# A change to a kernel

A Trainium2 kernel in Tile. Each change is traced through the code before it is run; then its result is given, and at the end why.

## The inputs

From the reference program:

~~~python
D_MODEL = 2048
BATCH = 1
SEQ = 256
DEPTH = 1
DEC_BATCH = 8
DEC_SEQ = 4
PAST_LEN = 2048
PAGE_SIZE = 128
POOL_WINDOWS = (2, 4, 8, 16)
N_POOL_GROUPS = len(POOL_WINDOWS)
POOL_GROUP = D_MODEL // 16
POOL_WIDTH = N_POOL_GROUPS * POOL_GROUP
POOL_BUF = max(POOL_WINDOWS) - 1
CONV_WIDTH = D_MODEL // 2
CONV_K = 3
CONV_BUF = CONV_K - 1
CHUNK = 128
N_SGU_GROUPS = 4
SGU_GROUP = D_MODEL // 16
SGU_WIDTH = N_SGU_GROUPS * SGU_GROUP
N_BRANCH = 3
D_FF = 4 * D_MODEL
N_MOD = 6
EPS = 1e-6
OFF_POOL = 0
OFF_CONV = OFF_POOL + POOL_WIDTH
OFF_SGU = OFF_CONV + 3 * CONV_WIDTH
OFF_GATE = OFF_SGU + 2 * SGU_WIDTH
N_IN = OFF_GATE + N_BRANCH * D_MODEL
kernel_name = "hybrid_pool_conv_sgu_decoder_step"
_drawn_inputs = setup_inputs
def setup_inputs(seed: int = 0) -> dict:
    key = jax.random.key(seed)
    ks = jax.random.split(key, 24)
    f32 = jnp.float32
    nrm = lambda k, shape, s: jax.random.normal(k, shape, f32) * s
    return {
        "x_prompt": nrm(ks[0], (BATCH, SEQ, D_MODEL), 1.0),
        "x_sample": nrm(ks[1], (DEC_BATCH, DEC_SEQ, D_MODEL), 1.0),
        "state_pool": nrm(ks[2], (DEPTH, DEC_BATCH, POOL_BUF, POOL_WIDTH), 1.0),
        "state_conv": nrm(ks[3], (DEPTH, DEC_BATCH, CONV_BUF, CONV_WIDTH), 1.0),
        "c_prompt": nrm(ks[4], (BATCH, D_MODEL), 1.0),
        "c_sample": nrm(ks[5], (DEC_BATCH, D_MODEL), 1.0),
        "norm1": 1.0 + nrm(ks[6], (DEPTH, D_MODEL), 0.05),
        "norm2": 1.0 + nrm(ks[7], (DEPTH, D_MODEL), 0.05),
        "w_ada": nrm(ks[8], (DEPTH, D_MODEL, N_MOD * D_MODEL), 0.5 * D_MODEL ** -0.5),
        "b_ada": nrm(ks[9], (DEPTH, N_MOD * D_MODEL), 0.02),
        "w_in": nrm(ks[10], (DEPTH, D_MODEL, N_IN), D_MODEL ** -0.5),
        "w_pool_grp": nrm(ks[11], (DEPTH, N_POOL_GROUPS, POOL_GROUP, POOL_GROUP), POOL_GROUP ** -0.5),
        "pool_scale": 1.0 + nrm(ks[12], (DEPTH, POOL_WIDTH), 0.1),
        "w_conv": nrm(ks[13], (DEPTH, CONV_K, CONV_WIDTH), CONV_K ** -0.5),
        "sgu_norm": 1.0 + nrm(ks[14], (DEPTH, SGU_WIDTH), 0.05),
        "w_sgu": nrm(ks[15], (DEPTH, N_SGU_GROUPS, CHUNK, CHUNK), CHUNK ** -0.5),
        "b_sgu": 1.0 + nrm(ks[16], (DEPTH, N_SGU_GROUPS, CHUNK), 0.1),
        "w_br_pool": nrm(ks[17], (DEPTH, POOL_WIDTH, D_MODEL), POOL_WIDTH ** -0.5),
        "w_br_conv": nrm(ks[18], (DEPTH, CONV_WIDTH, D_MODEL), CONV_WIDTH ** -0.5),
        "w_br_sgu": nrm(ks[19], (DEPTH, SGU_WIDTH, D_MODEL), SGU_WIDTH ** -0.5),
        "w_out": nrm(ks[20], (DEPTH, D_MODEL, D_MODEL), D_MODEL ** -0.5),
        "w_ff1": nrm(ks[21], (DEPTH, D_MODEL, D_FF), D_MODEL ** -0.5),
        "w_ff2": nrm(ks[22], (DEPTH, D_FF, D_MODEL), D_FF ** -0.5),
        "final_norm": 1.0 + nrm(ks[23], (D_MODEL,), 0.05),
    }
def setup_inputs(seed=0):
    import zlib
    import numpy as np
    out = dict(_drawn_inputs(seed))
    spreads = {}
    factors = {'pool_scale': 3.845, 'b_sgu': 4.886, 'norm2': 3.189}
    for name, (base, spread) in spreads.items():
        noise = np.random.default_rng([zlib.crc32(name.encode()), seed]).standard_normal(out[name].shape)
        drawn = base * np.exp(spread * noise) if base else spread * noise
        out[name] = __import__('jax').numpy.asarray(drawn.astype(out[name].dtype))
    for name, factor in factors.items():
        out[name] = (out[name] * factor).astype(out[name].dtype)
    return out
~~~

## The kernel

This version passes the check below.

~~~python
from contextlib import ExitStack
import concourse.bass as bass
import concourse.tile as tile
from concourse import mybir
from concourse.masks import make_identity
from concourse._compat import with_exitstack
F32 = mybir.dt.float32
F32R = mybir.dt.float32r
AF = mybir.ActivationFunctionType
ALU = mybir.AluOpType
AX = mybir.AxisListType
P = 128
D = 2048
KT = D // P
TP = 256
NS = 8
TS = 4
T = TP + NS * TS
NSEQ = NS + 1
TU = T + NSEQ + 1
EPS = 1e-6
OFF_P, OFF_XC, OFF_BC, OFF_CC, OFF_U, OFF_V, OFF_G = 0, 512, 1536, 2560, 3584, 4096, 4608
SQRT_2_PI = 0.7978845608028654
RAW = 9
LOOK_SPLIT = 3
@with_exitstack
def decoder_step(ctx: ExitStack, tc: tile.TileContext, A: dict, O: dict):
    nc = tc.nc
    V, S, G, PE = nc.vector, nc.scalar, nc.gpsimd, nc.tensor
    const = ctx.enter_context(tc.tile_pool(name="const", bufs=1))
    rawp = ctx.enter_context(tc.tile_pool(name="rawp", bufs=RAW))
    whp = ctx.enter_context(tc.tile_pool(name="whp", bufs=4))
    wlp = ctx.enter_context(tc.tile_pool(name="wlp", bufs=4))
    actp = ctx.enter_context(tc.tile_pool(name="actp", bufs=16))
    gp = ctx.enter_context(tc.tile_pool(name="gp", bufs=11))
    sp = ctx.enter_context(tc.tile_pool(name="sp", bufs=2))
    psA = ctx.enter_context(tc.tile_pool(name="psA", bufs=6, space=bass.MemoryType.PSUM))
    psB = ctx.enter_context(tc.tile_pool(name="psB", bufs=2, space=bass.MemoryType.PSUM))
    def raw(shape=(P, 2, 512)):
        return rawp.tile(list(shape), F32, tag="raw", name="raw")
    def gtile(shape=(P, 4, T)):
        return gp.tile(list(shape), F32, tag="g", name="g")
    def atile(dt=F32R, shape=(P, 4, TU)):
        return actp.tile(list(shape), dt, tag="act", name="act")
    def bankA():
        return psA.tile([P, 512], F32, tag="acc", name="acc")
    def bankB():
        return psB.tile([P, 512], F32, tag="misc", name="misc")
    cc = gtile((P, 2, 256))
    c72 = cc[0:72, 0, :]
    nc.sync.dma_start(out=c72[0:8, :], in_=A["c_prompt"].rearrange("o (i f) -> (o i) f", f=256))
    nc.sync.dma_start(out=c72[8:72, :], in_=A["c_sample"].rearrange("n (i f) -> (n i) f", f=256))
    xs = []
    for tt, (src, rows) in enumerate(((A["x_prompt"][0, 0:128, :], 128), (A["x_prompt"][0, 128:256, :], 128),
                                      (A["x_sample"].rearrange("n t d -> (n t) d"), 32))):
        halves = []
        for hf in range(2):
            t_ = atile(F32, (P, 1024))
            nc.sync.dma_start(out=t_[:rows], in_=src[:, hf * 1024:(hf + 1) * 1024])
            halves.append(t_)
        xs.append((halves, rows))
    vecs = gtile((P, 2, P))
    vecA = vecs[:, 0, :]
    G.dma_start(out=vecA[0:96], in_=A["b_ada"].rearrange("o (r f) -> (o r) f", f=P))
    G.dma_start(out=vecA[96:112], in_=A["norm1"].rearrange("o (r f) -> (o r) f", f=P))
    G.dma_start(out=vecA[112:128], in_=A["norm2"].rearrange("o (r f) -> (o r) f", f=P))
    NB = 44
    vecB = vecs[0:NB, 1, :]
    G.dma_start(out=vecB[0:4], in_=A["pool_scale"].rearrange("o (r f) -> (o r) f", f=P))
    G.dma_start(out=vecB[4:28], in_=A["w_conv"].rearrange("o k (r f) -> (o k r) f", f=P))
    G.dma_start(out=vecB[28:44], in_=A["final_norm"].rearrange("(r f) -> r f", f=P))
    ident = const.tile([P, P], F32, name="ident")
    make_identity(nc, ident)
    ones = const.tile([P, P], F32, name="ones")
    V.memset(ones, 1.0)
    th = cc[0:72, 1, :]
    S.activation(out=th, in_=c72, func=AF.Tanh, scale=0.5)
    V.scalar_tensor_tensor(out=th, in0=th, scalar=1.0, in1=c72, op0=ALU.add, op1=ALU.mult)
    V.tensor_scalar_mul(th, th, 0.5)
    cT = const.tile([P, KT, 32], F32, name="cT")
    V.memset(cT, 0.0)
    cps = bankB()
    for hf in range(2):
        PE.transpose(out=cps[:, hf * 72:hf * 72 + 72], in_=th[:, hf * P:(hf + 1) * P], identity=ident[:72, :72])
    V.tensor_copy(out=cT.rearrange("p (i h) s -> p h i s", h=2)[:, :, :, 0:NSEQ],
                  in_=cps[:, 0:144].rearrange("p (h s i) -> p h i s", h=2, i=8))
    vT = const.tile([P, P + NB], F32, name="vT")
    def prep_vec():
        vps = bankB()
        PE.transpose(out=vps[:, 0:P], in_=vecA, identity=ident)
        PE.transpose(out=vps[:, P:P + NB], in_=vecB, identity=ident[:NB, :NB])
        V.tensor_copy(out=vT, in_=vps[:, 0:P + NB])
    bT, n1T, n2T = vT[:, 0:96], vT[:, 96:112], vT[:, 112:128]
    psT, wcT, fnT = vT[:, 128:132], vT[:, 132:156], vT[:, 156:172]
    H = [None] * 4
    st = {}
    mod = const.tile([P, 6, KT, NSEQ], F32, name="mod")
    def mod_rows(m, k0, n):
        dst = mod[:, m, k0:k0 + n, :]
        V.tensor_tensor(out=dst, in0=dst, in1=bT[:, m * 16 + k0:m * 16 + k0 + n].unsqueeze(2).broadcast_to([P, n, NSEQ]),
                        op=ALU.add)
        if m in (1, 4):
            nT = n1T if m == 1 else n2T
            V.scalar_tensor_tensor(out=dst, in0=dst, scalar=1.0,
                                   in1=nT[:, k0:k0 + n].unsqueeze(2).broadcast_to([P, n, NSEQ]),
                                   op0=ALU.add, op1=ALU.mult)
    class AdaFirst:
        early, fenced = False, -1
        def __init__(self, st, t0, nt, steps):
            self.st, self.t0, self.nt, self.steps = st, t0, nt, steps
            self.nk = 8 // nt
            self.nraw = 2 * len(steps)
        def load(self):
            self.w = {}
            for i in self.steps:
                for m in range(2):
                    w = raw((P, self.nk, self.nt * P))
                    c0 = m * D + self.t0 * P
                    r0 = i * self.nk * P
                    nc.sync.dma_start(out=w, in_=A["w_ada"][0, r0:r0 + self.nk * P, c0:c0 + self.nt * P]
                                      .rearrange("(t p) n -> p t n", p=P))
                    self.w[i, m] = w
        def split(self):
            pass
        def mm(self):
            if self.steps[0] == 0:
                self.st["acc"] = bankB()
            acc = self.st["acc"][:, 0:self.nt * P]
            for s in self.steps:
                for i in range(self.nk):
                    kt = s * self.nk + i
                    for m in range(2):
                        j = 2 * m + i % 2
                        PE.matmul(out=acc[32 * j:32 * j + 32, :], lhsT=cT[:, kt, :], rhs=self.w[s, m][:, i, :],
                                  start=kt < 2, stop=kt >= KT - 2)
            if (self.steps[-1] + 1) * self.nk == KT:
                with tc.high_priority():
                    ev = sp.tile([P, 512], F32, tag="ev", name="ev", bufs=1)
                    S.copy(out=ev[:, 0:self.nt * P], in_=acc)
                    self.finish(ev)
            return []
        def finish(self, ev):
            t0, nt = self.t0, self.nt
            tp = bankB()
            for b in range(nt):
                PE.transpose(out=tp[:, b * P:(b + 1) * P], in_=ev[:, b * P:(b + 1) * P], identity=ident)
            tv = tp[:, 0:nt * P].rearrange("p (b m k s) -> p m b s k", b=nt, m=2, k=2)
            for m in range(2):
                V.tensor_reduce(out=mod[:, m, t0:t0 + nt, :], in_=tv[:, m, :, 0:NSEQ, :], axis=AX.X, op=ALU.add)
                mod_rows(m, t0, nt)
            q, b0 = t0 // 4, t0 % 4
            if H[q] is None:
                H[q] = (atile(), atile())
            st["fence"] = modulated(H[q], X[q], st["bc1"], q, 1, 0, b0, nt)
    def ada_first(t0, nt, per=2):
        s_ = {}
        return [AdaFirst(s_, t0, nt, list(range(i, i + per))) for i in range(0, 2 * nt, per)]
    class Ada:
        early, fenced = False, -1
        def __init__(self, st, m, kts):
            self.st, self.m, self.kts = st, m, kts
            self.nraw = 2 * len(kts)
        def load(self):
            self.w = {}
            for kt in self.kts:
                for hf in range(2):
                    w = raw((P, 1024))
                    c0 = self.m * D + hf * 1024
                    nc.sync.dma_start(out=w, in_=A["w_ada"][0, kt * P:(kt + 1) * P, c0:c0 + 1024])
                    self.w[kt, hf] = w
        def split(self):
            pass
        def mm(self):
            if self.kts[0] == 0:
                self.st["acc"] = bankB()
            acc = self.st["acc"]
            for kt in self.kts:
                for j in range(4):
                    PE.matmul(out=acc[32 * j:32 * j + 32, :], lhsT=cT[:, kt, :],
                              rhs=self.w[kt, j // 2][:, (j % 2) * 512:(j % 2 + 1) * 512],
                              start=kt == 0, stop=kt == KT - 1)
            if self.kts[-1] == KT - 1:
                ev = sp.tile([P, 512], F32, tag="ev", name="ev", bufs=1)
                S.copy(out=ev, in_=acc)
                return [(2, lambda: self.finish(ev))]
            return []
        def finish(self, ev):
            tp = bankB()
            for b in range(4):
                PE.transpose(out=tp[:, b * P:(b + 1) * P], in_=ev[:, b * P:(b + 1) * P], identity=ident)
            m = self.m
            V.tensor_copy(out=mod[:, m, :, :].rearrange("p (q b) s -> p q b s", b=4),
                          in_=tp.rearrange("p (b q s) -> p q b s", b=4, q=4)[:, :, :, 0:NSEQ])
            mod_rows(m, 0, KT)
    class Piece:
        nraw, early, fenced = 1, True, -1
        def __init__(self, st, src, k0, n0, kts, rhs, first, last, done, width=T):
            self.st, self.src, self.k0, self.n0, self.width = st, src, k0, n0, width
            self.kts, self.rhs, self.first, self.last, self.done = kts, rhs, first, last, done
            self.later, self.before, self.block, self.after = False, [], None, lambda: ()
        def load(self):
            self.w = raw()
            nc.sync.dma_start(out=self.w, in_=self.src[self.k0:self.k0 + 256, self.n0:self.n0 + 512]
                              .rearrange("(t p) n -> p t n", p=P))
        def split(self):
            self.wh = whp.tile([P, 2, 512], F32R, tag="wh", name="wh")
            self.wl = wlp.tile([P, 2, 512], F32R, tag="wl", name="wl")
            with ExitStack() as order:
                for ins in self.after():
                    order.enter_context(tc.issue_after(ins))
                S.copy(out=self.wh, in_=self.w)
                V.tensor_sub(out=self.wl, in0=self.w, in1=self.wh.bitcast(F32))
        def products(self, b):
            acc = self.st["acc"][b][:, 0:self.width]
            bs = slice(b * P, (b + 1) * P)
            for i, kt in enumerate(self.kts):
                xh, xl = self.rhs(kt)
                f, l = self.first and i == 0, self.last and i == 1
                PE.matmul(out=acc, lhsT=self.wh[:, i, bs], rhs=xh, start=f, stop=False)
                PE.matmul(out=acc, lhsT=self.wh[:, i, bs], rhs=xl, start=False, stop=False)
                PE.matmul(out=acc, lhsT=self.wl[:, i, bs], rhs=xh, start=False, stop=l)
        def mm(self):
            if self.first:
                self.st["acc"] = [bankA() for _ in range(4)]
            if self.later:
                return []
            for b in range(4):
                for p in self.before + [self]:
                    p.products(b)
                if self.block:
                    self.block(b, self.st["acc"][b][:, 0:self.width])
            if self.last:
                return self.done([a[:, 0:self.width] for a in self.st["acc"]]) or []
            return []
    def group(src, n0, kts, rhs, done, krow0=0, width=T):
        st = {}
        np_ = len(kts) // 2
        return [Piece(st, src, krow0 + i * 256, n0, kts[2 * i:2 * i + 2], rhs, i == 0, i == np_ - 1, done, width)
                for i in range(np_)]
    def chunked(src, n0, rhs, done, chunks):
        part = {}
        last = len(chunks) - 1
        def gather(c):
            def fn(ps):
                if c == 0:
                    part["t"] = atile(F32, (P, 4, T))
                t = part["t"]
                for b in range(4):
                    if c == 0:
                        S.copy(out=t[:, b, :], in_=ps[b])
                    else:
                        V.tensor_add(out=t[:, b, :], in0=ps[b], in1=t[:, b, :])
                if c == last:
                    return done([t[:, b, :] for b in range(4)], t)
            return fn
        return [group(src, n0, list(range(t0, t0 + nt)), rhs, gather(c), krow0=t0 * P)
                for c, (t0, nt) in enumerate(chunks)]
    class Call:
        nraw, early, fenced = 0, False, -1
        def __init__(self, fn, load=None):
            self.fn, self.ld = fn, load
        def load(self):
            if self.ld:
                self.ld()
        def split(self):
            pass
        def mm(self):
            return self.fn() or []
    def drive(items):
        pend = []
        nl = ns = held = 0
        for i, it in enumerate(items):
            while ns < min(len(items), i + LOOK_SPLIT):
                if items[ns].fenced > i:
                    break
                if nl == ns:
                    held += items[nl].nraw
                    items[nl].load()
                    nl += 1
                items[ns].split()
                if items[ns].early:
                    held -= items[ns].nraw
                ns += 1
                while nl < len(items) and held + items[nl].nraw <= RAW:
                    held += items[nl].nraw
                    items[nl].load()
                    nl += 1
            for h in it.mm():
                pend.append([h[0] + 1, h[1]])
            if not it.early:
                held -= it.nraw
            again = True
            for h in pend:
                h[0] -= 1
            while again:
                again = False
                for h in list(pend):
                    if h[0] <= 0:
                        pend.remove(h)
                        for n in h[1]() or []:
                            pend.append([n[0], n[1]])
                        again = True
        while pend:
            h = min(pend, key=lambda z: z[0])
            pend.remove(h)
            for n in h[1]() or []:
                pend.append([n[0] + h[0], n[1]])
    def split_into(hi, lo, src, scale=None):
        if scale is None:
            S.copy(out=hi, in_=src)
            V.tensor_sub(out=lo, in0=src, in1=hi.bitcast(F32))
        else:
            S.mul(out=hi, in_=src, mul=scale)
            V.scalar_tensor_tensor(out=lo, in0=src, scalar=scale, in1=hi.bitcast(F32),
                                   op0=ALU.mult, op1=ALU.subtract)
    def split_act(src, scale=None):
        hi, lo = atile(), atile()
        split_into(hi[:, :, 0:T], lo[:, :, 0:T], src, scale)
        return hi, lo
    def rstd_of(out, parts, n, name):
        v = sp.tile([P, out.shape[1]], F32, tag=name + "v", name=name + "v", bufs=1)
        t = sp.tile([P, out.shape[1]], F32, tag=name + "t", name=name + "t", bufs=1)
        V.memset(v, 1.0)
        for rows, c0, c1, src in parts:
            V.tensor_scalar(out=v[:rows, c0:c1], in0=src, scalar1=1.0 / n, scalar2=EPS, op0=ALU.mult, op1=ALU.add)
        S.activation(out=t, in_=v, func=AF.Sqrt)
        V.reciprocal(out=out, in_=t)
        V.scalar_tensor_tensor(out=t, in0=out, scalar=-0.5, in1=out, op0=ALU.mult, op1=ALU.mult)
        V.tensor_mul(out=t, in0=t, in1=v)
        V.scalar_tensor_tensor(out=out, in0=t, scalar=1.5, in1=out, op0=ALU.add, op1=ALU.mult)
    TILES = ((0, 128), (128, 128), (256, 32))
    def bcast_rstd(rstd, bank):
        ps = bank()
        for t_, (c0, n) in enumerate(TILES):
            dg = sp.tile([P, P], F32, tag="diag", name="diag")
            V.tensor_scalar_mul(dg[:n, :n], ident[:n, :n], rstd[:n, t_:t_ + 1])
            PE.matmul(out=ps[:, c0:c0 + n], lhsT=ones[:n, :], rhs=dg[:n, :n], start=True, stop=True)
        bc = sp.tile([P, T], F32, tag="rbc", name="rbc", bufs=1)
        S.copy(out=bc, in_=ps[:, 0:T])
        return bc
    def modulated(dst, x, bc, q, ms, mh, b0=0, n=4):
        hi, lo = dst[0][:, b0:b0 + n, 0:T], dst[1][:, b0:b0 + n, 0:T]
        t, x = gtile()[:, 0:n, :], x[:, b0:b0 + n, :]
        k0 = 4 * q + b0
        def per_seq(m):
            return mod[:, m, k0:k0 + n, 1:NSEQ].unsqueeze(3).broadcast_to([P, n, NS, TS])
        for b in range(n):
            V.scalar_tensor_tensor(out=t[:, b, 0:TP], in0=x[:, b, 0:TP], scalar=mod[:, ms, k0 + b, 0:1],
                                   in1=bc[:, 0:TP], op0=ALU.mult, op1=ALU.mult)
        ts_ = t[:, :, TP:T]
        V.tensor_tensor(out=ts_, in0=x[:, :, TP:T], in1=bc[:, TP:T].unsqueeze(1).broadcast_to([P, n, NS * TS]),
                        op=ALU.mult)
        t4 = ts_.rearrange("p b (n i) -> p b n i", i=TS)
        V.tensor_tensor(out=t4, in0=t4, in1=per_seq(ms), op=ALU.mult)
        V.tensor_tensor(out=t4, in0=t4, in1=per_seq(mh), op=ALU.add)
        for b in range(n):
            S.activation(out=hi[:, b, 0:TP], in_=t[:, b, 0:TP], func=AF.Identity, bias=mod[:, mh, k0 + b, 0:1])
        after_act = S.copy(out=hi[:, :, TP:T], in_=ts_)
        for b in range(n):
            V.scalar_tensor_tensor(out=lo[:, b, 0:TP], in0=t[:, b, 0:TP], scalar=mod[:, mh, k0 + b, 0:1],
                                   in1=hi[:, b, 0:TP].bitcast(F32), op0=ALU.add, op1=ALU.subtract)
        after_vec = V.tensor_sub(out=lo[:, :, TP:T], in0=ts_, in1=hi[:, :, TP:T].bitcast(F32))
        return after_act.ins, after_vec.ins
    def residual(x, q, b, ps, mg, eng=None):
        kt = 4 * q + b
        V.scalar_tensor_tensor(out=x[:, b, 0:TP], in0=ps[:, 0:TP], scalar=mod[:, mg, kt, 0:1],
                               in1=x[:, b, 0:TP], op0=ALU.mult, op1=ALU.add)
        t = sp.tile([P, NS * TS], F32, tag="rt", name="rt", bufs=2)
        V.tensor_tensor(out=t.rearrange("p (n i) -> p n i", i=TS), in0=ps[:, TP:T].rearrange("p (n i) -> p n i", i=TS),
                        in1=mod[:, mg, kt, 1:NSEQ].unsqueeze(2).broadcast_to([P, NS, TS]), op=ALU.mult)
        (eng or G).tensor_add(out=x[:, b, TP:T], in0=x[:, b, TP:T], in1=t)
    X = [gtile() for _ in range(4)]
    def prep_x():
        junk = gtile((P, 1024))
        ssx = const.tile([P, 3, 2], F32, name="ssx")
        V.memset(ssx, 1.0)
        for tt, (halves, rows) in enumerate(xs):
            for hf in range(2):
                S.activation(out=junk[:rows], in_=halves[hf][:rows], func=AF.Square,
                             accum_out=ssx[:rows, tt, hf:hf + 1])
        for b in range(KT):
            acc = bankA()
            for tt, (halves, rows) in enumerate(xs):
                PE.transpose(out=acc[:, tt * P:tt * P + rows],
                             in_=halves[b // 8][:rows, (b % 8) * P:(b % 8 + 1) * P], identity=ident[:rows, :rows])
            (V.tensor_copy if b % 2 else S.copy)(out=X[b // 4][:, b % 4, :], in_=acc[:, 0:T])
        ss1 = const.tile([P, 3], F32, name="ss1")
        V.tensor_reduce(out=ss1, in_=ssx, axis=AX.X, op=ALU.add)
        r1 = const.tile([P, 3], F32, name="r1")
        rstd_of(r1, [(P, 0, 3, ss1)], D, "n1")
        st["bc1"] = bcast_rstd(r1, bankA)
    def rhs_of(parts, width=T):
        def rhs(kt):
            hi, lo = parts[kt // 4]
            return hi[:, kt % 4, 0:width], lo[:, kt % 4, 0:width]
        return rhs
    wgp = const.tile([P, 4, P], F32, name="wgp")
    sgn = const.tile([P, 512], F32, name="sgn")
    bsg = const.tile([P, 4, P], F32, name="bsg")
    sgT = const.tile([P, 4, P], F32, name="sgT")
    bd = const.tile([32, 4, 32], F32, name="bd")
    rc = const.tile([P, 15], F32, name="rc")
    spT = const.tile([P, 4, 120], F32, name="spT")
    scT = const.tile([P, 8, 16], F32, name="scT")
    def load_consts():
        wsg = st["wsg"] = gtile((P, 4, P))
        nc.sync.dma_start(out=wsg, in_=A["w_sgu"][0].rearrange("g i j -> i g j"))
        st["stp"] = gtile((P, 512))
        nc.sync.dma_start(out=st["stp"][0:120], in_=A["state_pool"][0].rearrange("n k f -> (n k) f"))
        st["stc"] = gtile((P, 1024))
        nc.sync.dma_start(out=st["stc"][0:16], in_=A["state_conv"][0].rearrange("n k f -> (n k) f"))
        nc.sync.dma_start(out=sgn, in_=A["sgu_norm"].broadcast_to([P, 512]))
        nc.sync.dma_start(out=wgp, in_=A["w_pool_grp"][0].rearrange("g c d -> c g d"))
        nc.sync.dma_start(out=bsg.rearrange("p g i -> p (g i)"),
                    in_=A["b_sgu"].rearrange("o g i -> o (g i)").broadcast_to([P, 512]))
    def mask_consts():
        wsg = st["wsg"]
        G.affine_select(out=wsg, in_=wsg, compare_op=ALU.is_ge, fill=0.0, base=0, pattern=[[0, 4], [-1, P]],
                        channel_multiplier=1)
        G.memset(bd, 0.0)
        for t_ in range(15):
            G.memset(rc[:, t_:t_ + 1], 1.0 / (t_ + 1))
        nc.sync.dma_start(out=O["new_pool_sample"][0, :, 0:11, :], in_=A["state_pool"][0, :, 4:15, :])
    def prep_sgu():
        tp = bankB()
        for g in range(4):
            PE.transpose(out=tp[:, g * P:(g + 1) * P], in_=st["wsg"][:, g, :], identity=ident)
        V.tensor_copy(out=sgT.rearrange("p g i -> p (g i)"), in_=tp)
        for n in range(NS):
            G.dma_start(out=bd[4 * n:4 * n + 4, :, 4 * n:4 * n + 4], in_=sgT[0:4, :, 0:4])
    def prep_states():
        stp, stc = st["stp"], st["stc"]
        tp = bankB()
        for g in range(4):
            PE.transpose(out=tp[:, g * 120:(g + 1) * 120], in_=stp[0:120, g * P:(g + 1) * P], identity=ident[:120, :120])
        V.tensor_copy(out=spT.rearrange("p g r -> p (g r)"), in_=tp[:, 0:480])
        tp = bankB()
        for b in range(8):
            PE.transpose(out=tp[:, b * 16:(b + 1) * 16], in_=stc[0:16, b * P:(b + 1) * P], identity=ident[:16, :16])
        V.tensor_copy(out=scT.rearrange("p g r -> p (g r)"), in_=tp[:, 0:128])
    rhs_h = rhs_of(H)
    w_in = A["w_in"][0]
    K16 = list(range(KT))
    BR = [None] * 4
    def gelu2(v):
        t = gtile()
        S.activation(out=t, in_=v, func=AF.Square)
        V.tensor_scalar(out=t, in0=t, scalar1=0.044715, scalar2=1.0, op0=ALU.mult, op1=ALU.add)
        V.tensor_mul(out=t, in0=t, in1=v)
        S.activation(out=t, in_=t, func=AF.Tanh, scale=SQRT_2_PI)
        V.scalar_tensor_tensor(out=v, in0=t, scalar=1.0, in1=v, op0=ALU.add, op1=ALU.mult)
        return v
    def done_v(ps, t):
        st["gv"] = gelu2(t)
        return [(4, v_norm)]
    def v_norm():
        ss = const.tile([P, 3], F32, name="ssv")
        V.memset(ss, 1.0)
        rv = const.tile([P, 3], F32, name="rv")
        st["vt"] = [gtile((P, 512)), gtile((P, 512)), gtile((P, 512))]
        junk = gtile((P, 512))
        for tt, (c0, n) in enumerate(TILES):
            tp = bankB()
            for b in range(4):
                PE.transpose(out=tp[:n, b * P:(b + 1) * P], in_=st["gv"][:, b, c0:c0 + n], identity=ident)
            vt = st["vt"][tt]
            V.tensor_copy(out=vt[:n], in_=tp[:n])
            S.activation(out=junk[:n], in_=vt[:n], func=AF.Square, scale=0.5, accum_out=ss[:n, tt:tt + 1])
        rstd_of(rv, [(P, 0, 3, ss)], 512, "nv")
        V.tensor_scalar_mul(rv, rv, 0.5)
        for tt, (c0, n) in enumerate(TILES):
            vt = st["vt"][tt]
            V.scalar_tensor_tensor(out=vt[:n], in0=vt[:n], scalar=rv[:n, tt:tt + 1], in1=sgn[:n],
                                   op0=ALU.mult, op1=ALU.mult)
        G.dma_start(out=O["new_v_prompt"][0, 0], in_=st["vt"][1])
        G.dma_start(out=O["new_v_sample"][0].rearrange("n t f -> (n t) f"), in_=st["vt"][2][0:32])
        return [(3, spatial)]
    def spatial():
        sg = gtile()
        st["sg"] = sg
        vt = st["vt"]
        for g in range(4):
            gs = slice(g * P, (g + 1) * P)
            ps = bankB()
            for k in range(2):
                PE.matmul(out=ps[:, k * P:(k + 1) * P], lhsT=vt[k][:, gs], rhs=sgT[:, g, :], start=True, stop=True)
            PE.matmul(out=ps[:, TP:T], lhsT=vt[2][0:32, gs], rhs=bd[:, g, :], start=True, stop=True)
            V.tensor_tensor(out=sg[:, g, 0:TP].rearrange("p (k i) -> p k i", k=2),
                            in0=ps[:, 0:TP].rearrange("p (k i) -> p k i", k=2),
                            in1=bsg[:, g, :].unsqueeze(1).broadcast_to([P, 2, P]), op=ALU.add)
            V.tensor_tensor(out=sg[:, g, TP:T].rearrange("p (n i) -> p n i", i=TS),
                            in0=ps[:, TP:T].rearrange("p (n i) -> p n i", i=TS),
                            in1=bsg[:, g, 0:TS].unsqueeze(1).broadcast_to([P, NS, TS]), op=ALU.add)
    def done_u(ps, t):
        gu = gelu2(t)
        V.scalar_tensor_tensor(out=gu, in0=gu, scalar=0.5, in1=st["sg"], op0=ALU.mult, op1=ALU.mult)
        BR[3] = split_act(gu)
    WP = 15 + TP + NS * 19
    def done_p(ps, _):
        fs, ws = [], []
        for h in range(2):
            f = gtile((P, 2, WP))
            V.memset(f[:, :, 0:15], 0.0)
            for i in range(2):
                g = 2 * h + i
                S.copy(out=f[:, i, 15:15 + TP], in_=ps[g][:, 0:TP])
                fsam = f[:, i, 15 + TP:WP].rearrange("p (n k) -> p n k", k=19)
                S.copy(out=fsam[:, :, 15:19], in_=ps[g][:, TP:T].rearrange("p (n i) -> p n i", i=TS))
                G.tensor_copy(out=fsam[:, :, 0:15], in_=spT[:, g, :].rearrange("p (n k) -> p n k", k=15))
            fs.append(f)
        tail = gtile((P, 4, 47))
        for g in range(4):
            f = fs[g // 2][:, g % 2, :]
            G.tensor_copy(out=tail[:, g, 0:15], in_=f[:, TP:TP + 15])
            G.tensor_copy(out=tail[:, g, 15:47].rearrange("p (n i) -> p n i", i=TS),
                          in_=f[:, 15 + TP:WP].rearrange("p (n k) -> p n k", k=19)[:, :, 15:19])
        lad = gtile((P, 2, WP))
        for g in range(4):
            f = fs[g // 2][:, g % 2, :]
            if g % 2 == 0:
                ws.append(gtile((P, 2, WP)))
            cur, off = f, 0
            for s in range(g + 1):
                sh = 1 << s
                nxt = ws[g // 2][:, g % 2, :] if s == g else lad[:, s % 2, :]
                off += sh
                G.tensor_add(out=nxt[:, off:WP], in0=cur[:, off:WP], in1=cur[:, off - sh:WP - sh])
                cur = nxt
        st["ptail"], st["pf"], st["pw"] = tail, fs, ws
        return [(6, pool_diff)]
    def pool_diff():
        d = gtile()
        st["pd"] = d
        for g in range(4):
            f, cur = st["pf"][g // 2][:, g % 2, :], st["pw"][g // 2][:, g % 2, :]
            w = 2 << g
            V.scalar_tensor_tensor(out=d[:, g, 0:TP], in0=cur[:, 15:15 + TP], scalar=1.0 / w, in1=f[:, 15:15 + TP],
                                   op0=ALU.mult, op1=ALU.subtract)
            m = sp.tile([P, 15], F32, tag="edge", name="edge")
            V.tensor_mul(out=m[:, 0:w - 1], in0=cur[:, 15:15 + w - 1], in1=rc[:, 0:w - 1])
            V.tensor_sub(out=d[:, g, 0:w - 1], in0=m[:, 0:w - 1], in1=f[:, 15:15 + w - 1])
            sv = cur[:, 15 + TP:WP].rearrange("p (n k) -> p n k", k=19)[:, :, 15:19]
            fv = f[:, 15 + TP:WP].rearrange("p (n k) -> p n k", k=19)[:, :, 15:19]
            V.scalar_tensor_tensor(out=d[:, g, TP:T].rearrange("p (n i) -> p n i", i=TS), in0=sv, scalar=1.0 / w,
                                   in1=fv, op0=ALU.mult, op1=ALU.subtract)
        return [(2, pool_mm)]
    def pool_mm():
        y = gtile()
        for g in range(4):
            ps = bankB()
            PE.matmul(out=ps[:, 0:T], lhsT=wgp[:, g, :], rhs=st["pd"][:, g, :], start=True, stop=True)
            V.tensor_scalar_mul(y[:, g, :], ps[:, 0:T], psT[:, g:g + 1])
        BR[0] = split_act(y)
        tp = bankB()
        for g in range(4):
            PE.transpose(out=tp[0:47, g * P:(g + 1) * P], in_=st["ptail"][:, g, :], identity=ident)
        o = gtile((P, 512))
        S.copy(out=o[0:47], in_=tp[0:47])
        G.dma_start(out=O["new_pool_prompt"][0, 0], in_=o[0:15])
        for n in range(NS):
            G.dma_start(out=O["new_pool_sample"][0, n, 11:15, :], in_=o[15 + 4 * n:19 + 4 * n])
    WC = 2 + TP + NS * 6
    def done_xc(ps, t):
        st["xc"] = t
    def done_cc(h):
        def done(ps, _):
            z = gtile((P, 4, WC))
            zs = z[:, :, 2 + TP:WC].rearrange("p b (n k) -> p b n k", k=6)
            V.memset(z[:, :, 0:2], 0.0)
            for b in range(4):
                G.tensor_copy(out=zs[:, b, :, 0:2], in_=scT[:, 4 * h + b, :].rearrange("p (n k) -> p n k", k=2))
                V.tensor_mul(out=z[:, b, 2:2 + TP], in0=ps[b][:, 0:TP], in1=st["xc"][:, b, 0:TP])
                V.tensor_mul(out=zs[:, b, :, 2:6], in0=ps[b][:, TP:T].rearrange("p (n i) -> p n i", i=TS),
                             in1=st["xc"][:, b, TP:T].rearrange("p (n i) -> p n i", i=TS))
            cv = gtile((P, 4, WC))
            L = WC - 2
            for b in range(4):
                wk = [wcT[:, k * 8 + 4 * h + b:k * 8 + 4 * h + b + 1] for k in range(3)]
                S.mul(out=cv[:, b, 0:L], in_=z[:, b, 0:L], mul=wk[0])
                V.scalar_tensor_tensor(out=cv[:, b, 0:L], in0=z[:, b, 1:1 + L], scalar=wk[1], in1=cv[:, b, 0:L],
                                       op0=ALU.mult, op1=ALU.add)
                V.scalar_tensor_tensor(out=cv[:, b, 0:L], in0=z[:, b, 2:2 + L], scalar=wk[2], in1=cv[:, b, 0:L],
                                       op0=ALU.mult, op1=ALU.add)
            st["cv", h] = cv
            zt = sp.tile([P, 4, 18], F32, tag="zt", name="zt", bufs=1)
            G.tensor_copy(out=zt[:, :, 0:2], in_=z[:, :, TP:TP + 2])
            for b in range(4):
                G.tensor_copy(out=zt[:, b, 2:18].rearrange("p (n k) -> p n k", k=2), in_=zs[:, b, :, 4:6])
            return [(4, lambda: conv_tail(h, zt))]
        return done
    def conv_tail(h, zt):
        tp = bankB()
        for b in range(4):
            PE.transpose(out=tp[0:18, b * P:(b + 1) * P], in_=zt[:, b, :], identity=ident)
        o = gtile((P, 512))
        S.copy(out=o[0:18], in_=tp[0:18])
        hs = slice(h * 512, (h + 1) * 512)
        G.dma_start(out=O["new_conv_prompt"][0, 0, :, hs], in_=o[0:2])
        G.dma_start(out=O["new_conv_sample"][0, :, :, hs].rearrange("n k f -> (n k) f"), in_=o[2:18])
    def done_bc(h):
        def done(ps, _=None):
            cv = st["cv", h]
            cs = cv[:, :, TP:WC - 2 + 0].rearrange("p b (n k) -> p b n k", k=6)
            y = gtile()
            for b in range(4):
                V.tensor_mul(out=y[:, b, 0:TP], in0=ps[b][:, 0:TP], in1=cv[:, b, 0:TP])
                V.tensor_mul(out=y[:, b, TP:T].rearrange("p (n i) -> p n i", i=TS),
                             in0=ps[b][:, TP:T].rearrange("p (n i) -> p n i", i=TS), in1=cs[:, b, :, 2:6])
            BR[1 + h] = split_act(y)
        return done
    M = [None] * 4
    MH = [None] * 4
    def done_gate(ps):
        t = gtile()
        for b in range(4):
            S.activation(out=t[:, b, :], in_=ps[b], func=AF.Tanh, scale=0.5)
        st["gate"] = t
    def done_br(j, b3):
        def done(ps):
            t = st["gate"]
            if b3 == 0:
                M[j] = gtile()
            for b in range(4):
                dst = M[j] if b3 == 0 else t
                V.scalar_tensor_tensor(out=dst[:, b, :], in0=t[:, b, :], scalar=1.0, in1=ps[b],
                                       op0=ALU.add, op1=ALU.mult)
            if b3:
                G.tensor_add(out=M[j], in0=M[j], in1=t)
        return done
    def split_merged(q):
        MH[q] = split_act(M[q], 0.5)
    sq_acc = const.tile([P, T], F32, name="sq_acc")
    def add_squares(q):
        sq = gtile()
        S.activation(out=sq, in_=X[q], func=AF.Square)
        G.tensor_add(out=sq[:, 0:2, :], in0=sq[:, 0:2, :], in1=sq[:, 2:4, :])
        if q == 0:
            G.tensor_add(out=sq_acc, in0=sq[:, 0, :], in1=sq[:, 1, :])
        else:
            G.tensor_add(out=sq[:, 0, :], in0=sq[:, 0, :], in1=sq[:, 1, :])
            G.tensor_add(out=sq_acc, in0=sq_acc, in1=sq[:, 0, :])
    def done_out(q):
        def done(ps):
            for b in range(4):
                residual(X[q], q, b, ps[b], 2)
            scaled(q)
            add_squares(q)
        return done
    def sum_squares(name, more=None):
        ps = bankB()
        for t_, (c0, n) in enumerate(TILES):
            PE.matmul(out=ps[:n, t_:t_ + 1], lhsT=sq_acc[:, c0:c0 + n], rhs=ones[:, 0:1], start=True, stop=more is None)
            if more is not None:
                PE.matmul(out=ps[:n, t_:t_ + 1], lhsT=more[:, c0:c0 + n], rhs=ones[:, 0:1], start=False, stop=True)
        r = const.tile([P, 3], F32, name=name + "r")
        rstd_of(r, [(P, 0, 2, ps[:, 0:2]), (32, 2, 3, ps[0:32, 2:3])], D, name)
        return r
    H2 = [None] * 4
    U = [None] * 4
    def scaled(q):
        t = gtile((P, 4, TU))
        for b in range(4):
            V.tensor_scalar_mul(t[:, b, 0:TP], X[q][:, b, 0:TP], mod[:, 4, 4 * q + b, 0:1])
        V.tensor_tensor(out=t[:, :, TP:T].rearrange("p b (n i) -> p b n i", i=TS),
                        in0=X[q][:, :, TP:T].rearrange("p b (n i) -> p b n i", i=TS),
                        in1=mod[:, 4, 4 * q:4 * q + 4, 1:NSEQ].unsqueeze(3).broadcast_to([P, 4, NS, TS]), op=ALU.mult)
        G.tensor_copy(out=t[:, :, T:T + NSEQ], in_=mod[:, 3, 4 * q:4 * q + 4, :])
        G.memset(t[:, :, T + NSEQ:TU], 0.0)
        U[q] = (atile(), atile())
        split_into(U[q][0], U[q][1], t)
    def norm2_a():
        st["r2"] = sum_squares("n2")
    def norm2_b():
        st["bc2"] = bcast_rstd(st["r2"], bankB)
    def norm2_c(q):
        def fn():
            H2[q] = (atile(), atile())
            modulated(H2[q], X[q], st["bc2"], q, 4, 3)
        return fn
    F = [None] * 4
    R = [None] * 2
    def done_ff1(i):
        def done(ps):
            r = gtile()
            for b in range(4):
                S.activation(out=r[:, b, :], in_=ps[b], func=AF.Relu)
            V.tensor_mul(out=r, in0=r, in1=r)
            F[i] = split_act(r)
        return done
    def done_ff1_scaled(i):
        def done(ps):
            r = gtile()
            sh = sp.tile([P, 4, NSEQ], F32, tag="shc", name="shc", bufs=1)
            for b in range(4):
                V.tensor_mul(out=r[:, b, :], in0=ps[b][:, 0:T], in1=st["bc2"])
                V.tensor_copy(out=sh[:, b, :], in_=ps[b][:, T:T + NSEQ])
            rs = r[:, :, TP:T].rearrange("p b (n i) -> p b n i", i=TS)
            V.tensor_tensor(out=rs, in0=rs, in1=sh[:, :, 1:NSEQ].unsqueeze(3).broadcast_to([P, 4, NS, TS]), op=ALU.add)
            for b in range(4):
                S.activation(out=r[:, b, 0:TP], in_=r[:, b, 0:TP], func=AF.Relu, bias=sh[:, b, 0:1])
            S.activation(out=r[:, :, TP:T], in_=r[:, :, TP:T], func=AF.Relu)
            V.tensor_mul(out=r, in0=r, in1=r)
            R[i] = r
        return done
    def split_scaled():
        for i in range(2):
            F[i] = split_act(R[i])
    Y = [[None] * 2 for _ in range(3)]
    def done_ff2(q4, j):
        def done(ps):
            for b in range(4):
                residual(X[j], j, b, ps[b], 5)
            if q4 < 3:
                return
            add_squares(j)
            xf = gtile()
            for b in range(4):
                S.mul(out=xf[:, b, :], in_=X[j][:, b, :], mul=fnT[:, 4 * j + b:4 * j + b + 1])
            def out_t():
                for t_, (c0, n) in enumerate(TILES):
                    tp = bankB()
                    for b in range(4):
                        PE.transpose(out=tp[:n, b * P:(b + 1) * P], in_=xf[:, b, c0:c0 + n], identity=ident)
                    if j % 2 == 0:
                        Y[t_][j // 2] = atile(F32, (P, 1024))
                    (V.tensor_copy if t_ % 2 else S.copy)(out=Y[t_][j // 2][:n, (j % 2) * 512:(j % 2 + 1) * 512],
                                                          in_=tp[:n])
            return [(3, out_t)]
        return done
    def last_group(pieces):
        o = {}
        def transposes(b):
            for t_, (c0, n) in enumerate(TILES):
                PE.transpose(out=o["tp"][t_][:n, b * P:(b + 1) * P], in_=o["xf"][:, b, c0:c0 + n], identity=ident)
        def block(b, ps):
            if b == 0:
                o["tp"] = [bankA(), bankA(), bankB()]
                o["xf"], o["sq"] = gtile(), gtile()
            else:
                transposes(b - 1)
            x = X[3][:, b, :]
            residual(X[3], 3, b, ps, 5, V if b == 3 else G)
            S.activation(out=o["sq"][:, b, :], in_=x, func=AF.Square)
            if b < 3:
                G.tensor_add(out=sq_acc, in0=sq_acc, in1=o["sq"][:, b, :])
                S.mul(out=o["xf"][:, b, :], in_=x, mul=fnT[:, 12 + b:13 + b])
            else:
                V.tensor_scalar_mul(o["xf"][:, b, :], x, fnT[:, 12 + b:13 + b])
        def done(ps):
            r = sum_squares("n3", o["sq"][:, 3, :])
            transposes(3)
            dst = (O["y_prompt"][0, 0:128, :], O["y_prompt"][0, 128:256, :],
                   O["y_sample"].rearrange("n t d -> (n t) d"))
            def store(t_, hf):
                nc.sync.dma_start(out=dst[t_][:, hf * 1024:(hf + 1) * 1024], in_=Y[t_][hf][:TILES[t_][1]])
            def scale(eng, t_, hf, c0=0, src=None):
                n = TILES[t_][1]
                y = Y[t_][hf][:n, c0:c0 + 512] if hf else Y[t_][hf][:n]
                eng.tensor_scalar_mul(y, y if src is None else src[:n], r[:n, t_:t_ + 1])
            class ActMul:
                @staticmethod
                def tensor_scalar_mul(out, in_, m):
                    S.mul(out=out, in_=in_, mul=m)
            scale(V, 0, 0)
            store(0, 0)
            scale(ActMul, 1, 0)
            store(1, 0)
            for e, t_ in ((V, 0), (ActMul, 1), (V, 2)):
                scale(e, t_, 1, 512, o["tp"][t_])
                scale(e, t_, 1)
                store(t_, 1)
            scale(V, 2, 0)
            store(2, 0)
        for p in pieces[4:7]:
            p.later = True
        pieces[7].before, pieces[7].block, pieces[7].done = pieces[4:7], block, done
        return pieces
    def interleave(main, extra, tail):
        out, n, done = [], len(main) - tail, 0
        for i, x in enumerate(main):
            while done < len(extra) and done * n <= i * len(extra):
                out.append(extra[done])
                done += 1
            out.append(x)
        return out + extra[done:]
    chunks = [(0, 2), (2, 2), (4, 2), (6, 2), (8, 4), (12, 4)]
    first = [(OFF_V, done_v), (OFF_XC, done_xc), (OFF_CC, done_cc(0)), (OFF_BC, done_bc(0)), (OFF_U, done_u),
             (OFF_P, done_p), (OFF_XC + 512, done_xc), (OFF_CC + 512, done_cc(1))]
    first = [chunked(w_in, n0, rhs_h, dn, chunks) for n0, dn in first]
    a0 = ada_first(*chunks[0], per=1)
    fill = []
    for m in (2, 3, 4, 5):
        s_ = {}
        fill += [Ada(s_, m, [kt, kt + 1]) for kt in range(0, KT, 2)]
    items = [Call(prep_x)] + a0[0:2] + [Call(prep_vec)] + a0[2:]
    for c in range(len(chunks)):
        ps_ = [x for g_ in first for x in g_[c]]
        ex = ada_first(*chunks[c + 1]) if c + 1 < len(chunks) else fill[0:4]
        mix = interleave(ps_, ex, 2)
        if c == 3:
            mix = mix[:4] + [Call(mask_consts, load_consts)] + mix[4:]
        if c == 4:
            mix = mix[:4] + [Call(prep_states)] + mix[4:8] + [Call(prep_sgu)] + mix[8:]
        items += mix
    main = []
    main += group(w_in, OFF_BC + 512, K16, rhs_h, done_bc(1))
    brw = (A["w_br_pool"][0], A["w_br_conv"][0], A["w_br_sgu"][0])
    brk = ([0, 1, 2, 3], list(range(4, 12)), list(range(12, 16)))
    rhs_br = rhs_of(BR)
    for j in range(4):
        for b3 in range(3):
            main += group(w_in, OFF_G + b3 * D + j * 512, K16, rhs_h, done_gate)
            if j == 3 and b3 == 2:
                main.append(Call(lambda: [split_merged(q) for q in range(3)] and None))
            main += group(brw[b3], j * 512, brk[b3], rhs_br, done_br(j, b3))
    main.append(Call(lambda: split_merged(3)))
    rhs_m = rhs_of(MH)
    for q in range(4):
        main += group(A["w_out"][0], q * 512, K16, rhs_m, done_out(q))
    items += interleave(main[:-27], fill[4:24], 2)
    rhs_u, rhs_h2, rhs_f = rhs_of(U, TU), rhs_of(H2), rhs_of(F)
    w1, w2 = A["w_ff1"][0], A["w_ff2"][0]
    g0 = group(w1, 0, K16, rhs_u, done_ff1_scaled(0), width=TU)
    g1 = group(w1, 512, K16, rhs_u, done_ff1_scaled(1), width=TU)
    g2 = group(w1, 1024, K16, rhs_h2, done_ff1(2))
    g3 = group(w1, 1536, K16, rhs_h2, done_ff1(3))
    mlp = g0[0:3] + [Call(norm2_a)] + g0[3:5] + [Call(norm2_b)] + g0[5:]
    for q in range(4):
        mlp += [g1[2 * q], Call(norm2_c(q)), g1[2 * q + 1]]
    mlp += g2[0:1] + [Call(split_scaled)] + g2[1:] + g3
    items += interleave(main[-27:] + mlp, fill[24:], 4)
    for q4 in range(4):
        if q4:
            for i in range(4):
                items += group(w1, q4 * D + i * 512, K16, rhs_h2, done_ff1(i))
        for j in range(4):
            g_ = group(w2, j * 512, K16, rhs_f, done_ff2(q4, j), krow0=q4 * D)
            items += last_group(g_) if q4 == 3 and j == 3 else g_
    f = max(i for i, it in enumerate(items) if isinstance(it, AdaFirst) and it.t0 == 0)
    for it in [it for it in items if isinstance(it, Piece)][:3]:
        it.fenced, it.after = f + 1, lambda: st["fence"]
    drive(items)
_INS = ["x_prompt", "x_sample", "state_pool", "state_conv", "c_prompt", "c_sample", "norm1", "norm2", "w_ada",
        "b_ada", "w_in", "w_pool_grp", "pool_scale", "w_conv", "sgu_norm", "w_sgu", "b_sgu", "w_br_pool",
        "w_br_conv", "w_br_sgu", "w_out", "w_ff1", "w_ff2", "final_norm"]
_OUTS = [("y_prompt", (1, 256, 2048)), ("y_sample", (8, 4, 2048)), ("new_pool_prompt", (1, 1, 15, 512)),
         ("new_conv_prompt", (1, 1, 2, 1024)), ("new_v_prompt", (1, 1, 128, 512)),
         ("new_pool_sample", (1, 8, 15, 512)), ("new_conv_sample", (1, 8, 2, 1024)),
         ("new_v_sample", (1, 8, 4, 512))]
def kernel(**inputs):
    import numpy as _np
    import concourse.bacc as _bacc
    import concourse.tile as _tile
    from concourse import mybir as _mybir
    from concourse.bass_utils import run_bass_kernel_spmd as _run
    nc = _bacc.Bacc("TRN2", target_bir_lowering=False, num_devices=1, dynamic_dma_scratch_size=4096)
    arrays, ins, outs = {}, {}, {}
    for name in _INS:
        a = _np.ascontiguousarray(inputs[name])
        arrays[f"in_{name}"] = a
        ins[name] = nc.dram_tensor(f"in_{name}", a.shape, _mybir.dt.from_np(a.dtype), kind="ExternalInput").ap()
    for name, shape in _OUTS:
        outs[name] = nc.dram_tensor(f"out_{name}", shape, _mybir.dt.float32, kind="ExternalOutput").ap()
    with _tile.TileContext(nc) as tc:
        decoder_step(tc, ins, outs)
    r = _run(nc, [arrays], core_ids=[0])
    return tuple(r.results[0][f"out_{name}"] for name, _ in _OUTS)
~~~

## The check

Each version is built for the chip and then run in the instruction-level simulator with its race detector on. The run must end, and the outputs must be finite and agree with the reference within bounds. A version can fail by a data race, a semaphore race, a deadlock, NaN or inf, wrong values, a read of memory that it has not written, or a refusal by the build. The simulator fills memory that was never written with NaN and refuses most reads of bytes that still belong to an earlier tile. Tile gives a tile its slot at its first write; tiles of one tag take their slots in the order in which the code first writes them, while other ready work may be reordered; a deadlock over slots is found when the kernel is built. The race detector takes semaphore waits and drains, with what follows from them, as order. Queue order serves between TensorE's matmuls and transposes, except in the row-tile case below; on another engine it does not order a compute instruction's write after an earlier compute instruction's read, whatever the distance. It also counts as data races, when nothing orders them, two engines on one PSUM bank and 32-partition quadrant, reads included; two matmuls from different row tiles of one tiling mode into one bank and quadrant; and two Pool instructions in which different Q7 cores both read or both write the same 16 partitions, the cores being counted from each operand's start partition. A wait on an engine's compute instruction covers its earlier compute instructions. Most reads of SBUF or PSUM bytes last written under another tensor's name are refused, padding included.

## Change 1, to the kernel above

~~~diff
--- before.py
+++ after.py
@@ -270,7 +270,7 @@
         pend = []
         nl = ns = held = 0
         for i, it in enumerate(items):
-            while ns < min(len(items), i + LOOK_SPLIT):
+            while ns < len(items) and (ns <= i or sum(z.early for z in items[i:ns]) < LOOK_SPLIT):
                 if items[ns].fenced > i:
                     break
                 if nl == ns:
@@ -527,7 +527,7 @@
                 G.tensor_add(out=nxt[:, off:WP], in0=cur[:, off:WP], in1=cur[:, off - sh:WP - sh])
                 cur = nxt
         st["ptail"], st["pf"], st["pw"] = tail, fs, ws
-        return [(6, pool_diff)]
+        return [(12, pool_diff)]
     def pool_diff():
         d = gtile()
         st["pd"] = d
@@ -543,7 +543,7 @@
             fv = f[:, 15 + TP:WP].rearrange("p (n k) -> p n k", k=19)[:, :, 15:19]
             V.scalar_tensor_tensor(out=d[:, g, TP:T].rearrange("p (n i) -> p n i", i=TS), in0=sv, scalar=1.0 / w,
                                    in1=fv, op0=ALU.mult, op1=ALU.subtract)
-        return [(2, pool_mm)]
+        return [(4, pool_mm)]
     def pool_mm():
         y = gtile()
         for g in range(4):
@@ -572,22 +572,21 @@
                 V.tensor_mul(out=z[:, b, 2:2 + TP], in0=ps[b][:, 0:TP], in1=st["xc"][:, b, 0:TP])
                 V.tensor_mul(out=zs[:, b, :, 2:6], in0=ps[b][:, TP:T].rearrange("p (n i) -> p n i", i=TS),
                              in1=st["xc"][:, b, TP:T].rearrange("p (n i) -> p n i", i=TS))
-            cv = gtile((P, 4, WC))
-            L = WC - 2
-            for b in range(4):
-                wk = [wcT[:, k * 8 + 4 * h + b:k * 8 + 4 * h + b + 1] for k in range(3)]
-                S.mul(out=cv[:, b, 0:L], in_=z[:, b, 0:L], mul=wk[0])
-                V.scalar_tensor_tensor(out=cv[:, b, 0:L], in0=z[:, b, 1:1 + L], scalar=wk[1], in1=cv[:, b, 0:L],
-                                       op0=ALU.mult, op1=ALU.add)
-                V.scalar_tensor_tensor(out=cv[:, b, 0:L], in0=z[:, b, 2:2 + L], scalar=wk[2], in1=cv[:, b, 0:L],
-                                       op0=ALU.mult, op1=ALU.add)
-            st["cv", h] = cv
             zt = sp.tile([P, 4, 18], F32, tag="zt", name="zt", bufs=1)
             G.tensor_copy(out=zt[:, :, 0:2], in_=z[:, :, TP:TP + 2])
             for b in range(4):
                 G.tensor_copy(out=zt[:, b, 2:18].rearrange("p (n k) -> p n k", k=2), in_=zs[:, b, :, 4:6])
-            return [(4, lambda: conv_tail(h, zt))]
+            st["cv", h] = gtile((P, 4, WC))
+            steps = (0, 0, 1, 1) if h == 0 else (1, 2, 3, 4)
+            return [(n, lambda b=b: conv_block(h, z, b)) for b, n in enumerate(steps)] + [(6, lambda: conv_tail(h, zt))]
         return done
+    def conv_block(h, z, b):
+        cv, L = st["cv", h][:, b, :], WC - 2
+        wk = [wcT[:, k * 8 + 4 * h + b:k * 8 + 4 * h + b + 1] for k in range(3)]
+        S.mul(out=cv[:, 0:L], in_=z[:, b, 0:L], mul=wk[0])
+        for k in (1, 2):
+            V.scalar_tensor_tensor(out=cv[:, 0:L], in0=z[:, b, k:k + L], scalar=wk[k], in1=cv[:, 0:L],
+                                   op0=ALU.mult, op1=ALU.add)
     def conv_tail(h, zt):
         tp = bankB()
         for b in range(4):
~~~

### Trace

1. The hunks, in order.
- `drive`: the bound `i + LOOK_SPLIT` on `ns` becomes a count of `early` items in `items[i:ns]`. It touches the order of loads and splits, and tags `raw` (9), `wh`/`wl` (4 each) and, through `load_consts`, `g` (11).
- `done_p`: the delay of `pool_diff` goes from 6 to 12. This keeps `pf`, `pw` and `ptail` (tag `g`) longer.
- `pool_diff`: the delay of `pool_mm` goes from 2 to 4. It touches `pd`, `BR[0]` and `bankB`.
- `done_cc`: the convolution leaves `done` for four deferred `conv_block` calls, and `conv_tail` moves from 4 to 6. It touches `z`, `cv` (tag `g`), `zt` (1 buffer), `wcT`.
- `conv_block`: new function, the same three operations on one block `b`.

2. Lookahead at the start. Items are 0 `prep_x`, 1-2 `a0[0:2]`, 3 `prep_vec`, 4-5 `a0[2:]`. `interleave` emits an extra first (`0 * n <= 0`), so item 6 is an `AdaFirst`, 7, 8, 9 are pieces, 10 is an `AdaFirst` (n = 6, `1*6 <= 3*2`), 11 a piece. Here f = 5, so items 7-9 have `fenced` = 6. At i = 0 no early item is counted, so `ns` runs to 7 and stops at `items[7].fenced > 0`. The forced branch `if nl == ns` loads item 6 with no test against `RAW`: a0 holds 4 x 2 = 8 and item 6 adds 4, giving 12 against 9 slots.

3. Is 12 a deadlock? Raws 10-12 wait for raws 1-3, which are freed by the matmuls of items 1 and 2. Those need `cT`, a `bankB` and raws 1-4, all written with no need of raws 10-12. The other sync DMAs they could need (`cc`, `xs`) are issued before. Items 4 and 5 read raws 5-8, also already held. The wait therefore points only backwards and no cycle forms. Each item's `held -= it.nraw` is matched by its load, so the count returns below 9 and the next loads resume.

4. The fence. Can a first piece be split before `st["fence"]` exists? For i = 1..5 the loop breaks at item 7, since 6 > i. At i = 6 the test fails and the split runs. The fence was set in item 5's `mm`, through `finish` and `modulated`. Items 7, 8, 9 are split there, then the count is 3 and the loop stops. No KeyError. `ns <= i` still forces the current item.

5. `wh`/`wl` slots. At most 3 pieces from `items[i:]` are split when `mm(i)` is emitted. Middle trip: at i = 8 the count over [8:10] is 2, item 10 is passed, piece 11 is split; live are 8, 9, 11. Last trips: `pieces[4:7]` have `later`, and piece 7 multiplies all four. At piece 4 the split ones are 4, 5, 6; at piece 5, piece 7 joins them. That is 4 live in 4 buffers, with piece 3 multiplied already. This fits exactly.

6. Raw pressure later. `Ada` and long `AdaFirst` items hold 4 raws. The window may pass one or two of them with up to three pieces, and a piece frees its raw at `split`. Should `held` pass 9, the waiting load again waits for a matmul of an earlier item. That item's operands are earlier raws, or `wh` tiles made from them, so step 3's argument repeats. `split` itself reads only its raw, so splitting past a `Call` changes no data dependency.

7. `load_consts` has `nraw` 0 and may issue slightly sooner. Its three `g` tiles join X (4) and short-lived `modulated` temporaries, which is 7 plus a few of 11. They die in chunk 4, before the large users of chunk 5.

8. Chunk 5 order (16 pieces, 4 extras, n = 14; extras before indices 0, 4, 7, 11): A V0 V1 X0 X1 A C0 C1 B0 A B1 U0 U1 P0 A P1 x0 x1 c0 c1. For h = 0 the steps are (0,0,1,1). A returned n is stored as n + 1 and decremented in the same trip, so blocks 0 and 1 run after C1, and 2 and 3 after B0. `done_bc(0)` runs in B1's `mm`. All of `cv` is written first.

9. For h = 1, count items after P1: x0 1, x1 2, c0 3, c1 4, A 5, the eight BC2 pieces 6..13, A 14 (141 <= 20i first at i = 8), gate pieces from 15. Blocks run after 5, 6, 7, 8 and `conv_tail` after 10. `done_bc(1)` is at 13 and reads complete data. `pool_diff` runs after 12 and `pool_mm` after 16. The first read of `BR[0]` is at 23, after eight gate pieces 15..22. It is not None then.

10. Slots of tag `g` in that stretch. After `done_p`: X 4, `f` 2, `tail` 1, `ws` 2 = 9, with `lad` released after its last add. `z` makes 10 and `cv` 11. Does a twelfth tile come before a release? The next one is `o` in `conv_tail` at 10. `z` is last read by block 3 at 8 and by the `zt` copies, so `o` can take its slot, 11 live. Then `d` at 12 takes `o`'s slot once the two stores finish; these need nothing later. After `pool_diff`, four tiles go. `y` in `done_bc(1)` and in `pool_mm` fit. The `Ada` fill uses `ev`, not tag `g`. The total is exactly full but acyclic.

11. During `done_p`: X 4 + `f` 2 + `tail` + `lad` + `ws` 2 = 10, plus `o` of `conv_tail(0)`, now after P0: 11, and it frees on its DMA. At `done_cc(0)`: X 4, `vt` 3, `z`, `cv` = 9, and `sg` 10. Both fit.

12. Tag `act` (16): `conv_block` reads `z`, `cv` and `wcT`, none of them of this tag, so the xc and cc tiles are still last read in `done`. At 16: H 8 plus BR 8 = 16, with the XC2 and CC2 tiles released. This closes.

13. `zt` has one buffer. `zt(0)` is last read after P0 and `zt(1)` is written at c1. Transposes take `bankB` in turn; one may be held by an `Ada` accumulator, the other rotates, and each use is evicted before the next.

14. `conv_block` operands: `z[:, b, k:k + L]` with L = 304 + 2 - 2 + 2 - 2 = 304 and WC = 306, so k = 2 ends at 306. `cv[:, 0:304]` is written whole; `done_bc` reads 256..303 as 8 x 6 and 0..255. Columns 304-305 are never read. `lambda b=b` binds each block, and `z` and `h` are per call. The index `wcT` is unchanged, and None returns pass `or []`. Operands are SBUF on ScalarE and VectorE, all starting at partition 0, hence one quadrant. The cross-engine ACT-then-DVE chain on `cv` is ordinary tile access, and the waits come from the tracked dependencies.

15. Weighing. The arithmetic is unchanged and only emission order moves. The riskiest new accesses are the forced twelfth raw at i = 0, closed by the fact that items 1 and 2 need only raws 1-4, and the eleven full `g` slots at `done_cc(1)`, closed by `z` dying at block 3 before `o`. No fault is found, so the forecast is a pass, with residual risk in a slot deadlock.

Verdict before the run: it passes the check (chance of passing: 88 in 100).

### Result

The version passed the check. It also gave the right result on a Trainium2 chip.

## Why change 1 passed

A near version read memory that it had not written, or went out of bounds:

~~~text
RuntimeError: Attempt to read data for sbuf tensor g_2891 (id: 331) accessed memory that's potentially conflicting with
  - g_2393 (line 42, id: 276)
~~~

From that version to this one:

~~~diff
--- before.py
+++ after.py
@@ -578,5 +578,6 @@
                 G.tensor_copy(out=zt[:, b, 2:18].rearrange("p (n k) -> p n k", k=2), in_=zs[:, b, :, 4:6])
             st["cv", h] = gtile((P, 4, WC))
-            return [(1 + b, lambda b=b: conv_block(h, z, b)) for b in range(4)] + [(6, lambda: conv_tail(h, zt))]
+            steps = (0, 0, 1, 1) if h == 0 else (1, 2, 3, 4)
+            return [(n, lambda b=b: conv_block(h, z, b)) for b, n in enumerate(steps)] + [(6, lambda: conv_tail(h, zt))]
         return done
     def conv_block(h, z, b):
~~~

The weak point is `st["cv", 0]`: its convolution is now deferred, while `done_bc(0)` reads `cv[:, b, 0:TP]` and `cs` from inside B1's `mm`. `drive` stores a returned n as `h[0] + 1`, decrements it after the same `mm`, and runs it at zero. So n = 0 fires after C1 and n = 1 after the next item. The chunk 5 order is C0 C1 B0 A B1, which leaves two items between C1 and B1.

`steps = (0, 0, 1, 1)` puts blocks 0 and 1 after C1 and blocks 2 and 3 after B0, all before `done_bc(0)`. In the near version, `1 + b` puts block 0 after B0, block 1 after A, block 2 only after B1's `mm` and block 3 after U0. `done_bc(0)` then reads blocks 2 and 3 unwritten, in a slot that still holds an earlier `g` tile. `g_2891` is therefore likely that `cv`, and `g_2393` the old tenant.

The rule is the check's refusal of a read of bytes that belong to an earlier tile. The program order comes from the code: a read emitted before the write has no write to wait for. For h = 1 both versions use 1, 2, 3, 4, and `done_bc(1)` comes nine items after c1, so it is safe.

The trace in hindsight. The forecast was right. Step 8 decided it: it placed the h = 0 blocks after C1 and B0, ahead of `done_bc(0)` in B1. Step 9 did the same for h = 1.

Step 9 is false in "The first read of `BR[0]` is at 23, after eight gate pieces 15..22". A third fill item is due at `2 * 141 <= 20 * i`, i = 15, so gate pieces take 15..21 and 23, an `Ada` takes 22, and the first read is at 24. `pool_mm` at 16 still precedes it.

Step 6 argued the raw pressure in general and step 7 left "a few" temporaries uncounted. The build and run settle both doubts about slots, as well as the 12 raws and the full `g` tag.

To carry over. When a tile's writes are moved out of a completion callback into delayed calls, count the scheduler's trips, interleaved filler items included, from the producer to the first callback that reads the tile, and do it separately for each place the callback is used.
